# Rework of the first-projection weight load, the FFN convolution's seam between halves, DVE/Pool work placement and lane priorities, and the final add and store

A Trainium2 kernel in Tile, reviewed for correctness before it was run.

## The reference

~~~python
import math
import jax, jax.numpy as jnp
from jax import lax
import numpy as np
D_MODEL = 1024
BATCH = 1
SEQ = 1024
DEPTH = 1
D_MIX = D_MODEL
ATT_HEADS = 8
ATT_HEAD_DIM = 64
ATT_WIDTH = ATT_HEADS * ATT_HEAD_DIM
DILATED_GROUPS = ((128, 1), (512, 4), (2048, 16))
ATT_BLOCK = 128
MLSTM_HEADS = 4
MLSTM_HEAD_DIM = 128
MLSTM_WIDTH = MLSTM_HEADS * MLSTM_HEAD_DIM
MLSTM_CHUNK = 64
MLSTM_CONV = 4
D_FF = 2816
FFN_CONV = 3
EPS = 1e-6
PROJ_WIDTH = 3 * ATT_WIDTH + 4 * MLSTM_WIDTH + 2 * MLSTM_HEADS
SPLITS = (ATT_WIDTH, 2 * ATT_WIDTH, 3 * ATT_WIDTH,
          3 * ATT_WIDTH + MLSTM_WIDTH, 3 * ATT_WIDTH + 2 * MLSTM_WIDTH,
          3 * ATT_WIDTH + 3 * MLSTM_WIDTH, 3 * ATT_WIDTH + 4 * MLSTM_WIDTH,
          3 * ATT_WIDTH + 4 * MLSTM_WIDTH + MLSTM_HEADS)
kernel_name = "hymba_dilated_mlstm_convffn"
def _rmsnorm(x, w):
    xf = x.astype(jnp.float32)
    y = xf * lax.rsqrt(jnp.mean(xf * xf, axis=-1, keepdims=True) + EPS)
    return (y * w.astype(jnp.float32)).astype(x.dtype)
def _causal_dwconv(x, w, b):
    K = w.shape[0]
    S = x.shape[1]
    xp = jnp.pad(x, ((0, 0), (K - 1, 0), (0, 0)))
    y = b
    for j in range(K):
        y = y + xp[:, j:j + S, :] * w[j]
    return y
def _banded_attention(q, k, v, span):
    N, L, H, Dh = q.shape
    nb = -(-L // ATT_BLOCK)
    Lp = nb * ATT_BLOCK
    pad = ((0, 0), (0, Lp - L), (0, 0), (0, 0))
    def blocks(t):
        return jnp.pad(t.astype(jnp.float32), pad).reshape(N, nb, ATT_BLOCK, H, Dh)
    qb, kb, vb = blocks(q), blocks(k), blocks(v)
    def with_prev(t):
        prev = jnp.pad(t, ((0, 0), (1, 0), (0, 0), (0, 0), (0, 0)))[:, :-1]
        return jnp.concatenate([prev, t], axis=2)
    kk, vv = with_prev(kb), with_prev(vb)
    s = jnp.einsum('nbqhd,nbkhd->nbhqk', qb, kk) * (Dh ** -0.5)
    qi = jnp.arange(ATT_BLOCK)[:, None]
    kj = jnp.arange(2 * ATT_BLOCK)[None, :]
    dist = ATT_BLOCK + qi - kj
    key_pos = (jnp.arange(nb)[:, None, None] - 1) * ATT_BLOCK + kj[None]
    mask = (dist >= 0) & (dist <= span) & (key_pos >= 0)
    s = jnp.where(mask[None, :, None], s, -jnp.inf)
    m = jnp.max(s, axis=-1, keepdims=True)
    p = jnp.exp(s - m)
    den = jnp.sum(p, axis=-1, keepdims=True)
    o = jnp.einsum('nbhqk,nbkhd->nbqhd', p / den, vv).reshape(N, Lp, H, Dh)[:, :L]
    lse = (m + jnp.log(den))[..., 0].transpose(0, 1, 3, 2).reshape(N, Lp, H)[:, :L]
    return o, lse
def _dilated_attention(q, k, v):
    B, S, H, Dh = q.shape
    outs, lses = [], []
    for window, dil in DILATED_GROUPS:
        L = S // dil
        def to_sub(t):
            return t.reshape(B, L, dil, H, Dh).transpose(0, 2, 1, 3, 4).reshape(B * dil, L, H, Dh)
        o, lse = _banded_attention(to_sub(q), to_sub(k), to_sub(v), window // dil)
        outs.append(o.reshape(B, dil, L, H, Dh).transpose(0, 2, 1, 3, 4).reshape(B, S, H, Dh))
        lses.append(lse.reshape(B, dil, L, H).transpose(0, 2, 1, 3).reshape(B, S, H))
    wts = jax.nn.softmax(jnp.stack(lses, axis=0), axis=0)
    return jnp.sum(wts[..., None] * jnp.stack(outs, axis=0), axis=0)
def _mlstm_chunkwise(q, k, v, log_i, log_f):
    B, S, H, D = q.shape
    Lc = MLSTM_CHUNK
    nc = S // Lc
    def chunks(t):
        return t.reshape(B, nc, Lc, H, D).transpose(0, 3, 1, 2, 4)
    def chunks_g(t):
        return t.reshape(B, nc, Lc, H).transpose(0, 3, 1, 2)
    qc, kc, vc = chunks(q), chunks(k), chunks(v)
    li, lf = chunks_g(log_i), chunks_g(log_f)
    bcum = jnp.cumsum(lf, axis=-1)
    g = bcum[..., -1]
    a = g[..., None] - bcum + li
    def step(carry, xs):
        C, n, m = carry
        k_j, v_j, a_j, g_j = xs
        m_new = jnp.maximum(g_j + m, jnp.max(a_j, axis=-1))
        decay = jnp.exp(g_j + m - m_new)
        w = jnp.exp(a_j - m_new[..., None])
        C_new = decay[..., None, None] * C + jnp.einsum('bhs,bhsv,bhsk->bhvk', w, v_j, k_j)
        n_new = decay[..., None] * n + jnp.einsum('bhs,bhsk->bhk', w, k_j)
        return (C_new, n_new, m_new), (C, n, m)
    init = (jnp.zeros((B, H, D, D), jnp.float32), jnp.zeros((B, H, D), jnp.float32),
            jnp.zeros((B, H), jnp.float32))
    xs = (kc.transpose(2, 0, 1, 3, 4), vc.transpose(2, 0, 1, 3, 4),
          a.transpose(2, 0, 1, 3), g.transpose(2, 0, 1))
    _, (C_prev, n_prev, m_prev) = lax.scan(step, init, xs)
    C_prev = C_prev.transpose(1, 2, 0, 3, 4)
    n_prev = n_prev.transpose(1, 2, 0, 3)
    m_prev = m_prev.transpose(1, 2, 0)
    causal = jnp.tril(jnp.ones((Lc, Lc), dtype=bool))
    dmat = jnp.where(causal, bcum[..., :, None] - bcum[..., None, :] + li[..., None, :], -jnp.inf)
    inter_log = bcum + m_prev[..., None]
    m_t = jnp.maximum(inter_log, jnp.max(dmat, axis=-1))
    scores = jnp.einsum('bhctd,bhcsd->bhcts', qc, kc) * jnp.exp(dmat - m_t[..., None])
    inter = jnp.exp(inter_log - m_t)
    num = (jnp.einsum('bhcts,bhcsd->bhctd', scores, vc)
           + inter[..., None] * jnp.einsum('bhcvk,bhctk->bhctv', C_prev, qc))
    den = jnp.sum(scores, axis=-1) + inter * jnp.einsum('bhck,bhctk->bhct', n_prev, qc)
    h = num / jnp.maximum(jnp.abs(den), jnp.exp(-m_t))[..., None]
    return h.transpose(0, 2, 3, 1, 4).reshape(B, S, H, D)
def _hybrid_mixer(h, w_in, mlstm_conv_w, mlstm_conv_b, mlstm_i_bias, mlstm_f_bias,
                  att_out_norm_w, mlstm_out_norm_w, w_out):
    B, S, _ = h.shape
    proj = h @ w_in
    aq, ak, av, mq, mk, mv, mo, mig, mfg = jnp.split(proj, SPLITS, axis=-1)
    def att_heads(t):
        return t.reshape(B, S, ATT_HEADS, ATT_HEAD_DIM)
    att = _dilated_attention(att_heads(aq), att_heads(ak), att_heads(av))
    att = _rmsnorm(att, att_out_norm_w.reshape(ATT_HEADS, ATT_HEAD_DIM)).reshape(B, S, ATT_WIDTH)
    mqk = jax.nn.silu(_causal_dwconv(jnp.concatenate([mq, mk], axis=-1), mlstm_conv_w, mlstm_conv_b))
    mq, mk = jnp.split(mqk, 2, axis=-1)
    def ml_heads(t):
        return t.astype(jnp.float32).reshape(B, S, MLSTM_HEADS, MLSTM_HEAD_DIM)
    log_i = (mig + mlstm_i_bias).astype(jnp.float32)
    log_f = jax.nn.log_sigmoid((mfg + mlstm_f_bias).astype(jnp.float32))
    hm = _mlstm_chunkwise(ml_heads(mq), ml_heads(mk) * (MLSTM_HEAD_DIM ** -0.5), ml_heads(mv),
                          log_i, log_f)
    hm = _rmsnorm(hm, mlstm_out_norm_w.reshape(MLSTM_HEADS, MLSTM_HEAD_DIM)).reshape(B, S, MLSTM_WIDTH)
    hm = jax.nn.sigmoid(mo.astype(jnp.float32)) * hm
    y = jnp.concatenate([att, hm], axis=-1).astype(h.dtype)
    return y @ w_out
def _conv_ffn(h, w_ffn_up, ffn_conv_w, ffn_conv_b, w_ffn_down):
    u = _causal_dwconv(h @ w_ffn_up, ffn_conv_w, ffn_conv_b)
    gate, val = jnp.split(u, 2, axis=-1)
    return (jax.nn.silu(gate) * val) @ w_ffn_down
def setup_inputs(seed: int = 0) -> dict:
    key = jax.random.key(seed)
    ks = jax.random.split(key, 17)
    f32 = jnp.float32
    def nrm(k, shape, scale):
        return jax.random.normal(k, shape, f32) * scale
    def gain(k, shape):
        return 1.0 + 0.02 * jax.random.normal(k, shape, f32)
    f_bias = (jnp.linspace(3.0, 6.0, MLSTM_HEADS, dtype=f32)[None, :]
              + 0.1 * jax.random.normal(ks[5], (DEPTH, MLSTM_HEADS), f32))
    return {
        "x": jax.random.normal(ks[0], (BATCH, SEQ, D_MODEL), f32),
        "w_in": nrm(ks[1], (DEPTH, D_MODEL, PROJ_WIDTH), D_MODEL ** -0.5),
        "mlstm_conv_w": nrm(ks[2], (DEPTH, MLSTM_CONV, 2 * MLSTM_WIDTH), MLSTM_CONV ** -0.5),
        "mlstm_conv_b": nrm(ks[3], (DEPTH, 2 * MLSTM_WIDTH), 0.01),
        "mlstm_i_bias": nrm(ks[4], (DEPTH, MLSTM_HEADS), 0.1),
        "mlstm_f_bias": f_bias,
        "att_out_norm_w": gain(ks[6], (DEPTH, ATT_WIDTH)),
        "mlstm_out_norm_w": gain(ks[7], (DEPTH, MLSTM_WIDTH)),
        "w_out": nrm(ks[8], (DEPTH, D_MIX, D_MODEL), D_MIX ** -0.5),
        "mixer_norm_w": gain(ks[9], (DEPTH, D_MODEL)),
        "ffn_norm_w": gain(ks[10], (DEPTH, D_MODEL)),
        "w_ffn_up": nrm(ks[11], (DEPTH, D_MODEL, 2 * D_FF), D_MODEL ** -0.5),
        "ffn_conv_w": nrm(ks[12], (DEPTH, FFN_CONV, 2 * D_FF), FFN_CONV ** -0.5),
        "ffn_conv_b": nrm(ks[13], (DEPTH, 2 * D_FF), 0.01),
        "w_ffn_down": nrm(ks[14], (DEPTH, D_FF, D_MODEL), D_FF ** -0.5),
        "final_norm_w": gain(ks[15], (D_MODEL,)),
    }
def reference(x, w_in, mlstm_conv_w, mlstm_conv_b, mlstm_i_bias, mlstm_f_bias,
              att_out_norm_w, mlstm_out_norm_w, w_out, mixer_norm_w, ffn_norm_w,
              w_ffn_up, ffn_conv_w, ffn_conv_b, w_ffn_down, final_norm_w):
    h = x
    for layer in range(DEPTH):
        h = h + _hybrid_mixer(_rmsnorm(h, mixer_norm_w[layer]), w_in[layer],
                              mlstm_conv_w[layer], mlstm_conv_b[layer],
                              mlstm_i_bias[layer], mlstm_f_bias[layer],
                              att_out_norm_w[layer], mlstm_out_norm_w[layer], w_out[layer])
        h = h + _conv_ffn(_rmsnorm(h, ffn_norm_w[layer]), w_ffn_up[layer],
                          ffn_conv_w[layer], ffn_conv_b[layer], w_ffn_down[layer])
    return _rmsnorm(h, final_norm_w)
_first_inputs = setup_inputs
def setup_inputs(seed=0):
    import zlib
    import numpy as np
    out = dict(_first_inputs(seed))
    spreads = {}
    factors = {'mlstm_conv_b': 8.0,
     'mlstm_i_bias': 8.0,
     'att_out_norm_w': 4.533,
     'mlstm_out_norm_w': 8.0,
     'ffn_norm_w': 4.723,
     'ffn_conv_b': 8.0,
     'final_norm_w': 2.859}
    for name, (base, spread) in spreads.items():
        noise = np.random.default_rng([zlib.crc32(name.encode()), seed]).standard_normal(out[name].shape)
        drawn = base * np.exp(spread * noise) if base else spread * noise
        out[name] = __import__('jax').numpy.asarray(drawn.astype(out[name].dtype))
    for name, factor in factors.items():
        out[name] = (out[name] * factor).astype(out[name].dtype)
    return out
_narrow_inputs = setup_inputs
def setup_inputs(seed=0):
    out = dict(_narrow_inputs(seed))
    wider = {'mlstm_i_bias': 12.0,
     'att_out_norm_w': 3.13,
     'mlstm_out_norm_w': 3.37,
     'final_norm_w': 3.23}
    for name, times in wider.items():
        mean = out[name].mean()
        out[name] = (mean + times * (out[name] - mean)).astype(out[name].dtype)
    return out
_drawn_inputs = setup_inputs
def setup_inputs(seed=0):
    import zlib
    import numpy as np
    out = dict(_drawn_inputs(seed))
    spreads = {}
    factors = {}
    for name, (base, spread) in spreads.items():
        noise = np.random.default_rng([zlib.crc32(name.encode()), seed]).standard_normal(out[name].shape)
        drawn = base * np.exp(spread * noise) if base else spread * noise
        out[name] = __import__('jax').numpy.asarray(drawn.astype(out[name].dtype))
    for name, factor in factors.items():
        out[name] = (out[name] * factor).astype(out[name].dtype)
    return out
~~~

## The kernel before

This version passed the check below.

Parts that the change does not touch are left out, as marked.

~~~python
import math
from contextlib import ExitStack
import concourse.bass as bass
import concourse.tile as tile
from concourse import mybir
from concourse._compat import with_exitstack
F32 = mybir.dt.float32
F32R = mybir.dt.float32r
BF = mybir.dt.bfloat16
AF = mybir.ActivationFunctionType
OP = mybir.AluOpType
AX = mybir.AxisListType
S = 1024
D = 1024
NB = 8
DFF = 2816
NK = DFF // 128
EPS = 1e-6
NPAGE = 48
NBANK = 8
PGW = 1040
P_XN, P_FN, P_CW, P_CB, P_AW, P_MW, P_FW, P_FB, P_GB, P_N = (
    0, 8, 16, 48, 56, 60, 64, 64 + 132, 64 + 132 + 44, 64 + 132 + 52)
class Clock:
    SETS = {AF.Silu: 1, AF.Sigmoid: 2, AF.Ln: 3, AF.Exp: 0}
# ... lines 26 to 46 left out
    def ready(self, ap):
        return max(self.wr.get(c, 0.0) for c in self.cells(ap))
    def last(self, ap):
        return self.acc.get(ap.tensor.name, 0.0)
    def start(self, eng, cost, outs, ins, lat=0.13):
# ... lines 52 to 142 left out
INF = float("inf")
SLACK = 0.6
# ... lines 145 to 186 left out
def tile_hybrid_layer(ctx, tc, xT, x, w_t, w_v, w_g, w_o, w_uq, w_dq, params, fnw, c_id, c_att, c_sel,
                      c_rst, c_tri, out):
    nc = tc.nc
    clk = Clock()
    pe = Engine(clk, nc.tensor, "pe")
    act = Engine(clk, nc.scalar, "act")
    dve = Engine(clk, nc.vector, "dve")
    pool = Engine(clk, nc.gpsimd, "pool")
    consts = ctx.enter_context(tc.tile_pool(name="consts", bufs=1))
    pages = ctx.enter_context(tc.tile_pool(name="pages", bufs=NPAGE))
    small = ctx.enter_context(tc.tile_pool(name="small", bufs=4))
    dram = ctx.enter_context(tc.tile_pool(name="dram", bufs=1, space=bass.MemoryType.DRAM))
    parked = [dram.tile([128, 1024], F32, name=f"parked{i}") for i in range(8)]
    psum = ctx.enter_context(tc.tile_pool(name="psum", bufs=1, space=bass.MemoryType.PSUM))
    tsum = {p: dram.tile([DFF // 2, 512], F32, name=f"tsum{p}") for p in (4, 5, 6, 7)}
    usum = {p: dram.tile([DFF, 512], F32, name=f"usum{p}") for p in (3, 5, 6, 7)}
    hpark = [dram.tile([128, 1024], F32, name=f"hpark{i}") for i in range(8)]
# ... lines 204 to 207 left out
    def page(name, dt=F32):
        slot[0] = freep.pop(0)
        t = pages.tile([128, PGW], dt, tag="pg", name=name)
        clk.floor[t.tensor.name] = slot[0]
        return t
    def free(*ts):
        for t in ts:
            freep.append(clk.last(t))
    banks = [psum.tile([128, 512], F32, name=f"bank{i}") for i in range(NBANK)]
    clk.psum.update(t.tensor.name for t in banks)
    freeb.extend(banks)
    def bank(name=None):
        t = min(freeb, key=clk.last)
        freeb.remove(t)
        return t
    def freebank(t):
        freeb.append(t)
    def when(nd):
        tiles, pg, bk, cond, keep, kb = nd
        t = 0.0
        if cond is not None:
            c = cond()
            if not c:
                return INF
            if c is not True and isinstance(c, float):
                t = c
        for n, q, r in ((pg, freep, keep), (bk, freeb, kb)):
            if n:
                if n + r > len(q):
                    return INF
                t = max(t, q[n - 1] if q is freep else sorted(clk.last(b) for b in q)[n - 1])
        for a in tiles:
            t = max(t, clk.ready(a))
        return t
    lanes = Lanes(clk, when)
    lanes.free = lambda: (len(freep), len(freeb))
    def dma(dst, src):
        nc.sync.dma_start(dst, src)
        n = 512
        for d in dst.shape[1:]:
            n *= d
        t = max(clk.eng.get("dma", 1.7), clk.floor.get(dst.tensor.name, 0.0))
        clk.eng["dma"] = t + n / 358e3
        clk.acc[dst.tensor.name] = clk.eng["dma"] + 1.2
        for k in clk.cells(dst):
            clk.wr[k] = clk.eng["dma"] + 1.2
            clk.weng[k] = "dma"
    def f32(ap):
        return ap.bitcast(F32)
    def copy(out_, in_, scale=None):
        if clk.eng.get("act", 0.0) <= clk.eng.get("dve", 0.0):
            act.activation(out_, in_, AF.Copy, **({} if scale is None else {"scale": scale}))
        elif scale is None:
            dve.tensor_copy(out_, in_)
        else:
            dve.tensor_scalar(out_, in_, scale, None, op0=OP.mult)
    def mm3(o, lh, ll, rh, rl, start, stop):
        pe.matmul(o, lh, rh, start=start, stop=False)
        pe.matmul(o, lh, rl, start=False, stop=False)
        pe.matmul(o, ll, rh, start=False, stop=stop)
    hold = set()
    PB = 3.0
    class Feed:
        def __init__(self, units, ahead, reserve, wait=None):
            self.units, self.ahead, self.reserve, self.wait = units, ahead, reserve, wait
            self.raw, self.done = [], {}
            self.used = self.nf = self.ns = 0
        def start(self):
            lanes.add(self.load(), 1)
            lanes.add(self.split(), 2)
        def load(self):
            if self.wait is not None:
                yield need(cond=self.wait)
            for n, u in list(enumerate(self.units))[self.nf:]:
                yield need(pg=len(u), keep=self.reserve,
                           cond=lambda: n < self.used + self.ahead + 2 and len(self.raw) < 2)
                pgs = []
                self.fetch(n)
        def fetch(self, n):
            pgs = []
            for s in self.units[n]:
                t = page(f"wr{n}")
                dma(t[:, :s.shape[-1]], s)
                pgs.append(t)
            self.raw.append((n, pgs))
            self.nf = n + 1
        def split(self):
            for n, u in list(enumerate(self.units))[self.ns:]:
                yield need(cond=lambda: self.raw and n < self.used + self.ahead)
                yield need(*self.raw[0][1], pg=2 * len(u))
                self.split_next()
        def split_next(self):
            n, raws = self.raw.pop(0)
            res = []
            for raw, s in zip(raws, self.units[n]):
                w = s.shape[-1]
                hi = page(f"w{n}h", F32R)
                lo = page(f"w{n}l", F32R)
                copy(hi[:, :w], raw[:, :w])
                e = dve if hold or clk.eng.get("pool", 0.0) > clk.eng.get("dve", 0.0) + PB else pool
                e.tensor_tensor(lo[:, :w], raw[:, :w], f32(hi[:, :w]), op=OP.subtract)
                free(raw)
                res.append((hi, lo))
            self.done[n] = res
            self.ns = n + 1
        def get(self, n):
            self.used = n + 1
            return self.done.pop(n)
        def put(self, whl):
            for hi, lo in whl:
                free(hi, lo)
    def wneed(whl, **k):
        return need(*[t for p in whl for t in p], **k)
    units, plan = [], []
    def unit(kind, arg, src):
        units.append(src)
        plan.append((kind, arg))
    order = "m3 g0 g1 v0 m4 m5 v1 m6 m7 a0 h0 h1 h2 h3 a1 h4 h5 h6 h7"
    for o in order.split():
        n = int(o[1])
        if o[0] == "m":
            unit("ml", n, [w_t[n]])
        elif o[0] == "h":
            unit("att", n, [w_t[8 + n]])
        elif o[0] == "g":
            unit("g", n, [w_g[n, 0], w_g[n, 1]])
        elif o[0] == "v":
            unit("mv", n, [w_v[2 + n, 0], w_v[2 + n, 1]])
        else:
            unit("av", n, [w_v[n, 0], w_v[n, 1]])
    feed = Feed(units, 1, 6)
    pr = consts.tile([128, P_N], F32)
    ident = consts.tile([128, 128], F32)
    warm = page("warm", BF)
    dve.memset(warm[:, :512], 0.0)
    half = consts.tile([128, 8], F32)
    dve.memset(half, -0.5)
    lnk = consts.tile([128, 1], F32)
    dve.memset(lnk, math.log(128.0))
    selr = consts.tile([64, 512], F32R)
    tri = consts.tile([128, 128], F32)
    rn = consts.tile([128, 8], F32)
    ss = consts.tile([128, 8], F32)
    gn = consts.tile([128, 8, 8], F32)
    rcol = consts.tile([128, 8, 4], F32)
    icol = consts.tile([128, 8, 4], F32)
    tcol = consts.tile([128, 8, 4], F32)
    dec = consts.tile([128, 4, 8], F32)
    st2 = consts.tile([128, 8], F32)
    rs2 = consts.tile([128, 8], F32)
    st3 = consts.tile([128, 8], F32)
    xh = [page(f"xh{k}", F32R) for k in range(8)]
    xl = [page(f"xl{k}", F32R) for k in range(8)]
    w0 = [page(f"w0r{c}") for c in range(3)]
    w0h = [page(f"w0h{c}", F32R) for c in range(3)]
    w0l = [page(f"w0l{c}", F32R) for c in range(3)]
    raws = {}
    H = [slice(0, 512), slice(512, 1024)]
    def load_x(k, hf):
        if hf == 0:
            raws[k] = page("xr")
        dma(raws[k][:, H[hf]], xT[k * 128:(k + 1) * 128, H[hf]])
    def load_w0(k, n):
        sl = slice(k * 128, (k + n) * 128)
        for c in range(3):
            dma(w0[c][:, sl], w_t[c][:, sl])
    def load_nat(i):
        t = page("xnat")
        dma(t[:, :D], x[i * 128:(i + 1) * 128, :])
        raws["n", i] = t
    def split_x(k, hf):
        wn = pr[:, P_XN + k:P_XN + k + 1]
        xr = raws[k]
        act.activation(xh[k][:, H[hf]], xr[:, H[hf]], AF.Copy, scale=wn)
        dve.scalar_tensor_tensor(xl[k][:, H[hf]], xr[:, H[hf]], wn, f32(xh[k][:, H[hf]]), op0=OP.mult,
                                 op1=OP.subtract)
        if hf:
            free(raws.pop(k))
    def split_w0(k, n):
        sl = slice(k * 128, (k + n) * 128)
        for c in range(3):
            dve.tensor_copy(w0h[c][:, sl], w0[c][:, sl])
            pool.tensor_tensor(w0l[c][:, sl], w0[c][:, sl], f32(w0h[c][:, sl]), op=OP.subtract)
    def stat(i):
        t = raws.pop(("n", i))
        if i % 2:
            dve.tensor_tensor_reduce(out=t[:, :D], in0=t[:, :D], in1=t[:, :D], scale=1.0, scalar=0.0, op0=OP.mult,
                                     op1=OP.add, accum_out=ss[:, i:i + 1])
        else:
            act.activation(t[:, :D], t[:, :D], AF.Square, accum_out=ss[:, i:i + 1])
        free(t)
    warmp = bank("warm")
    for _ in range(10):
        pe.matmul(warmp, warm[:, :128], warm[:, :512], start=True, stop=True)
    freebank(warmp)
    free(warm)
    act.activation(ss, half, AF.Copy)
    acc0 = [[bank("p0") for _ in range(2)] for _ in range(3)]
    dma(pr, params)
    load_x(0, 0)
    load_w0(0, 1)
    load_x(0, 1)
    load_w0(1, 1)
    load_x(1, 0)
    load_x(1, 1)
    split_w0(0, 1)
    split_x(0, 0)
    split_x(0, 1)
    rst_pg = page("rst")
    rst = rst_pg[0:4, :S]
    for k in range(8):
        if k == 0:
            load_w0(2, 2)
            load_x(2, 0)
            load_x(2, 1)
        elif k + 2 < 8:
            if k == 2:
                load_w0(4, 4)
            load_x(k + 2, 0)
            load_x(k + 2, 1)
        if k == 4:
            feed.fetch(0)
            dma(ident, c_id)
            for i in range(4):
                load_nat(i)
        if k == 5:
            for i in range(4, 8):
                load_nat(i)
            sel_pg = page("sel")
            sel = sel_pg[:, :512]
            dma(sel, c_sel)
            dma(tri, c_tri)
            dma(rst, c_rst)
            matt = page("matt")
            dma(matt[:, :S], c_att)
        if k + 1 < 8:
            split_x(k + 1, 0)
            split_x(k + 1, 1)
        if k == 0:
            split_w0(1, 1)
        elif k == 1:
            split_w0(2, 2)
        elif k == 3:
            split_w0(4, 4)
        if k == 6:
            feed.split_next()
        if k >= 6:
            for i in range(4 * (k - 6), 4 * (k - 6) + 4):
                stat(i)
        ks = slice(k * 128, (k + 1) * 128)
        for hf in range(2):
            for n in range(3):
                for c in range(3):
                    pe.matmul(acc0[c][hf], (w0l if n == 1 else w0h)[c][:, ks], (xl if n == 2 else xh)[k][:, H[hf]],
                              start=k == 0 and n == 0, stop=k == 7 and n == 2)
    dve.tensor_scalar(ss, ss, 1.0 / D, EPS, op0=OP.mult, op1=OP.add)
    pool.tensor_tensor(rn, ss, half, op=OP.pow)
    free(*w0, *w0h, *w0l)
    R = page("R")
    def row_scale():
        yield need(rn, bk=1)
        pR = bank()
        for hf in range(2):
            yield need(R)
            for i in range(4):
                j = hf * 4 + i
                pe.transpose(pR[:, i * 128:(i + 1) * 128], rn[:, j:j + 1].to_broadcast([128, 128]), ident)
            act.activation(R[:, H[hf]], pR, AF.Copy)
        freebank(pR)
        flags.add("R")
    flags = set()
    lanes.add(row_scale(), 2.5)
    qk = {}
    FGB = 4
    HL = 3
    def fin_ready(ps, hf):
        if hf < len(ps) and "R" in flags:
            return max(clk.ready(ps[hf]), 1e-9)
        return False
    def ml_conv(c, ps):
        h, isk = divmod(c, 2)
        for hf in range(2):
# ... lines 490 to 494 left out
            freebank(ps[hf])
        ch = 4 * isk + h
        cw = lambda j: pr[:, P_CW + ch * 4 + j:P_CW + ch * 4 + j + 1]
        yield need(z)
        act.activation(a[:, :S], z[:, :S], AF.Identity, scale=cw(3), bias=pr[:, P_CB + ch:P_CB + ch + 1])
        for j in (2, 1, 0):
            sh = 3 - j
            yield need(a)
            dve.scalar_tensor_tensor(a[:, sh:S], z[:, :S - sh], cw(j), a[:, sh:S], op0=OP.mult, op1=OP.add)
        free(z)
        yield need(a)
        act.activation(a[:, :S], a[:, :S], AF.Silu)
        qk[c] = a
    for c in range(3):
        lanes.add(ml_conv(c, acc0[c]), 3)
    def setup():
        yield need(sel)
# ... lines 512 to 521 left out
    def evac_g(pc, i, p):
        if pc == 0:
            act.activation(sgv(i, 0, 260), p, AF.Sigmoid, scale=rn[:, i:i + 1])
        else:
            act.activation(sgv(i, 260, 512), p[:, :252], AF.Sigmoid, scale=rn[:, i:i + 1])
            act.activation(gn[:, i, :], p[:, 252:260], AF.Copy, scale=rn[:, i:i + 1])
    def evac_mv(pc, i, p):
        act.activation(va[2 * pc][:, i, 0:128], p[:, 0:128], AF.Copy, scale=rn[:, i:i + 1])
        act.activation(va[2 * pc + 1][:, i, 0:128], p[:, 128:256], AF.Copy, scale=rn[:, i:i + 1])
    def avv(pc, i):
        return av[pc][i // 2][:, :1024].rearrange("p (i h d) -> p i h d", i=2, h=4)[:, i % 2]
# ... lines 533 to 593 left out
    G = {}
    def gates():
        yield need(cond=lambda: ("g", 1) in flags)
        yield need(gn)
        gs = [small.tile([128, 8, 4], F32, name=f"g{n}", bufs=1) for n in "eult"]
# ... lines 599 to 688 left out
    def mlstm(h):
# ... lines 690 to 695 left out
        sq = small.tile([128, 8], F32, name="msq", bufs=2)
        Cp = None
        for hf in range(2):
# ... lines 699 to 703 left out
            ET = page("ET")
# ... lines 705 to 718 left out
            ST = page("ST")
# ... lines 720 to 731 left out
            for i, c in enumerate(cs):
# ... lines 733 to 740 left out
                if c < 7:
                    Cn = small.tile([128, 129], F32, name="mC", bufs=4)
# ... lines 743 to 759 left out
        dn = small.tile([128, 8], F32, name="mdn", bufs=2)
# ... lines 761 to 787 left out
    def stacks(h, ps):
# ... lines 789 to 800 left out
        A = slice(0, S)
# ... lines 802 to 812 left out
        den = small.tile([128, 8], F32, name="aden", bufs=4)
# ... lines 814 to 817 left out
    def scores():
        for h, pr_ in pairs:
# ... lines 820 to 822 left out
            for i in (2 * pr_, 2 * pr_ + 1):
# ... lines 824 to 826 left out
                if new:
                    Pg.append(page("P"))
                    P = Pg[-1][:, :n]
                else:
                    P = Pg[0][:, n - 128:2 * n - 128]
                nmx = small.tile([128, 3], F32, name="nmx", bufs=8)
# ... lines 833 to 859 left out
    def trans():
        for h, pr_ in pairs:
# ... lines 862 to 864 left out
            for t in range(pr_ + 1):
                yield need(P0, P1, bk=1, pg=1, cond=lambda: len(TT) + len(ev) < 4)
                p = bank("pT")
                T = page("PT", F32R)
# ... lines 869 to 886 left out
    def values():
        for h, pr_ in pairs:
# ... lines 889 to 893 left out
            for t in range(pr_ + 1):
                yield need(cond=lambda: (h, pr_, t) in TT)
                T = TT[h, pr_, t]
# ... lines 897 to 910 left out
    def fold(h, pr_, o):
        yield need(o)
        s_ = small.tile([64, 256], F32, name="osum", bufs=2)
# ... lines 914 to 923 left out
    def att_norm(g):
        yield need(OT[g], pg=2)
        ya[g] = page(f"ya{g}")
        ms = small.tile([128, 8, 2], F32, name="ams", bufs=2)
        dn = small.tile([128, 8, 2], F32, name="adn", bufs=2)
        hp_ = small.tile([128, 8, 2], F32, name="ahp", bufs=2)
# ... lines 930 to 1005 left out
    def output():
# ... lines 1007 to 1025 left out
        wo = [ofeed.get(2)]
        yield need(cond=lambda: 3 in ofeed.done)
        wo.append(ofeed.get(3))
        yield need(*[t for g in range(4) for t in yT["a", g]])
        yield need(pg=8, keep=2)
        flags.add("x2")
        hold.add("h2")
        for f in range(8):
            x2f.append(page(f"x2f{f}"))
        for i in range(8):
            for hf in range(2):
# ... lines 1037 to 1045 left out
    def rms(i, st, rs):
# ... lines 1047 to 1050 left out
        yield need(st)
        dve.tensor_scalar(st[:, i:i + 1], st[:, i:i + 1], 1.0 / D, EPS, op0=OP.mult, op1=OP.add)
        pool.tensor_tensor(rs[:, i:i + 1], st[:, i:i + 1], half[:, 0:1], op=OP.pow)
        yield need(rs)
    def h2(i, po):
        yield from add_h(i, 1, po)
        yield from rms(i, st2, rs2)
        yield need(pg=1)
        xn_ = page("xn2")
        dve.tensor_scalar(xn_[:, :D], hp[i][:, :D], rs2[:, i:i + 1], None, op0=OP.mult)
        ts = slice(i * 128, (i + 1) * 128)
        for g in range(2):
            yield need(xn_, bk=1)
            p = bank("ph2")
            for f in range(4):
                pe.transpose(p[:, f * 128:(f + 1) * 128], xn_[:, (g * 4 + f) * 128:(g * 4 + f + 1) * 128], ident)
            yield need(p)
            for f in range(4):
                ft = g * 4 + f
                wc = pr[:, P_FN + ft:P_FN + ft + 1]
                act.activation(x2f[ft][:, ts], p[:, f * 128:(f + 1) * 128], AF.Copy, scale=wc)
            freebank(p)
        free(xn_)
        store(hpark[i], hp[i][:, :S])
        free(hp[i])
        if i == 7:
            hold.discard("h2")
            flags.add("h2")
        half_ready[i] = max(clk.ready(x2f[7]), clk.ready(x2f[3]))
    lanes.add(project(), 10)
    lanes.add(output(), 11)
    fins = []
    NH = NK // 2
    LA = 5
    LU = 5
    NP = 4
    gate, gpage, gparked = {}, {}, set()
    gp = [dram.tile([128, 1024], F32, name=f"gp{k}") for k in range(NK)]
    L, U = slice(0, 512), slice(512, 1024)
    ADD, SUB = OP.add, OP.subtract
    def two(out_, a, b, op):
        end = {}
        for n in ("dve", "pool"):
            c = clk.cost(n, "tensor_tensor", [out_], [a, b], {})
            end[n] = clk.start(n, c, [out_], [a, b]) + c
        (pool if end["pool"] + 0.3 < end["dve"] else dve).tensor_tensor(out_, a, b, op=op)
    def split(t, src):
        copy(t[:, L], src)
        yield need(t[:, L])
        two(t[:, U], src, f32(t[:, L]), SUB)
    def blocks_ready(hf):
        r = [half_ready.get(i, INF) for i in range(4 * hf, 4 * hf + 4)]
        return max(r) if max(r) < INF else False
    xb = {}
    def x_block(p, f, src, wait, sums=(), done=()):
        yield need(pg=1, keep=2, cond=wait)
        t = page(f"xb{p}", F32R)
        for s_ in sums:
            two(*[s_[0](), s_[1](), s_[2]()], SUB)
        yield need(src())
        yield from split(t, src())
        xb.setdefault(p, {})[f] = t
        for d in done:
            free(d())
    def x_blocks():
        tmp = {}
        a, b = (lambda f: lambda: blocks_ready(0)), (lambda f: lambda: len(xb.get(2, ())) == 4 and blocks_ready(1))
        lo, up = (lambda f, h: lambda: x2f[f][:, h]), (lambda f, h: lambda: x2f[f + 4][:, h])
        tm = lambda f, h: lambda: tmp[f][:, h]
        for f in range(4):
            lanes.add(x_block(1, f, lo(f, L), a(f)), 2.0 + 0.01 * f)
            lanes.add(x_block(2, f, up(f, L), a(f)), 2.05 + 0.01 * f)
            lanes.add(x_block(3, f, up(f, U), b(f)), 2.1 + 0.01 * f)
        yield need(cond=lambda: len(xb.get(3, ())) == 4)
        for f in range(4):
            yield need(pg=1)
            tmp[f] = page("xt")
            then = (lambda q: lambda: len(xb.get(q, ())) == 4)
            lanes.add(x_block(6, f, tm(f, L), lambda: True,
                              ((lo(f, U), lo(f, U), lo(f, L)), (tm(f, L), up(f, U), lo(f, U)))), 2.2 + 0.01 * f)
            lanes.add(x_block(5, f, lo(f, U), then(6)), 2.3 + 0.01 * f)
            lanes.add(x_block(7, f, tm(f, U), then(5), ((tm(f, U), tm(f, L), lo(f, L)),)), 2.4 + 0.01 * f)
            lanes.add(x_block(4, f, up(f, L), (lambda f: lambda: f in xb.get(7, ()))(f),
                              ((up(f, L), up(f, L), tm(f, L)),),
                              tuple((lambda t: lambda: t)(t) for t in (x2f[f], x2f[f + 4], tmp[f]))), 2.4 + 0.01 * f)
    lanes.add(x_blocks(), 2.0)
    usteps = [(c, p) for c in range(NP) for p in (1, 2)] + [(c, 3) for c in range(NP)]
    usteps += [(c, p) for c in range(NP) for p in (6, 5, 7, 4)]
    usteps += [(c, p) for c in range(NP, NK) for p in (1, 2, 6, 5, 3, 7, 4)]
    uraw, Ub = {}, {}
    xdone = lambda: len(xb.get(4, ())) == 4
    uused = [0]
    def u_load():
        where = {1: w_uq[0, 0], 2: w_uq[0, 1], 4: w_uq[1, 1], **usum}
        yield need(cond=lambda: "x2" in flags)
        for n in range(0, len(usteps), 2):
            yield need(cond=lambda: n < uused[0] + LU + 2)
            yield need(pg=1, keep=3 if xdone() else 7)
            t = page("ur")
            for j in range(2):
                c, p = usteps[n + j]
                dma(t[:, (L, U)[j]], where[p][c * 128:(c + 1) * 128, :])
                uraw[n + j] = t
    def u_side():
        for n in range(len(usteps)):
            yield need(cond=lambda: n in uraw and n < uused[0] + LU)
            r = uraw.pop(n)
            src = r[:, (L, U)[n % 2]]
            yield need(src, pg=1, keep=1 if xdone() else 2)
            t = page("W", F32R)
            yield from split(t, src)
            if n % 2:
                free(r)
            Ub[n] = t
    lanes.add(u_load(), 1.3)
    lanes.add(u_side(), 2.5)
    ut, ua, q5, edges = {}, {}, {}, {}
    def conv_half(c, isv, hf, p, held=True):
        ch = c + isv * NK
        cw = lambda j: pr[:, P_FW + ch * 3 + j:P_FW + ch * 3 + j + 1]
        if hf == 0:
            yield need(pg=1)
            ua[c, isv] = page("ua")
            edges[c, isv] = small.tile([128, 2], F32, name="edge", bufs=8)
        else:
            yield need(cond=lambda: (c, isv, 0) in flags)
        a, edge = ua[c, isv], edges[c, isv]
        yield need(p)
        ah = a[:, H[hf]]
        act.activation(ah, p, AF.Identity, scale=cw(2), bias=pr[:, P_FB + ch:P_FB + ch + 1])
        yield need(a)
        for j in (1, 0):
            sh = 2 - j
            dve.scalar_tensor_tensor(ah[:, sh:], p[:, :512 - sh], cw(j), ah[:, sh:], op0=OP.mult, op1=OP.add)
        if hf == 0:
            dve.tensor_scalar(edge, p[:, 510:512], cw(0), None, op0=OP.mult)
            dve.scalar_tensor_tensor(edge[:, 0:1], p[:, 511:512], cw(1), edge[:, 0:1], op0=OP.mult, op1=OP.add)
        else:
            dve.tensor_add(ah[:, 0:2], ah[:, 0:2], edge)
        if held:
            freebank(p)
        flags.add((c, isv, hf))
        if hf == 0:
            return
        del ua[c, isv], edges[c, isv]
        yield need(a)
        if not isv:
            act.activation(a[:, :S], a[:, :S], AF.Silu)
            gate[c] = a
            return
        yield need(cond=lambda: c in gate)
        g = gate.pop(c)
        yield need(g)
        dve.tensor_mul(a[:, :S], a[:, :S], g[:, :S])
        free(g)
        yield need(a)
        store(gp[c], a[:, :S])
        free(a)
        gparked.add(c)
    def u_evac(c, p, b):
        if p == 1:
            yield need(b, pg=1)
            ut[c] = page("ut")
            act.activation(ut[c][:, L], b, AF.Copy)
            freebank(b)
            flags.add((c, "r"))
            return
        yield need(cond=lambda: (c, "r") in flags)
        t = ut[c]
        yield need(b, t)
        if p == 2:
            dve.tensor_tensor(b, b, t[:, L], op=ADD)
            flags.add((c, "C11"))
            yield from conv_half(c, 0, 0, b)
        elif p == 6:
            yield need(cond=lambda: (c, "C11") in flags)
            dve.tensor_tensor(t[:, L], t[:, L], b, op=SUB)
            freebank(b)
            flags.add((c, "u2"))
        elif p == 5:
            yield need(t, cond=lambda: (c, "u2") in flags and (c >= NP or (c, "C12") in flags))
            q5[c] = b
            if c < NP:
                dve.tensor_tensor(t[:, U], t[:, U], t[:, L], op=ADD)
                dve.tensor_tensor(t[:, U], t[:, U], b, op=SUB)
# ... lines 1236 to 1238 left out
            flags.add((c, "u4"))
        elif p == 3 and c < NP:
            act.activation(t[:, U], b, AF.Copy)
            freebank(b)
            flags.add((c, "C12"))
        elif p == 3:
            yield need(cond=lambda: (c, "u4") in flags)
            dve.tensor_tensor(b, b, t[:, U], op=ADD)
            flags.add((c, "C12"))
            yield from conv_half(c, 0, 1, b)
        elif p == 7:
            yield need(cond=lambda: (c, "u4") in flags)
            dve.tensor_tensor(t[:, L], t[:, L], b, op=ADD)
            freebank(b)
            b = q5.pop(c)
            dve.tensor_tensor(b, b, t[:, L], op=SUB)
            flags.add((c, "C22"))
            yield from conv_half(c, 1, 1, b)
        else:
            yield need(cond=lambda: (c, "C22") in flags)
            dve.tensor_tensor(b, b, t[:, L], op=SUB)
            yield need(cond=lambda: ((c, 0, 1) if c < NP else (c, "C12")) in flags)
            free(t)
            yield from conv_half(c, 1, 0, b)
    def store(dst, src):
        nc.sync.dma_start(dst, src)
        n = 512
        for d in src.shape[1:]:
# ... lines 1267 to 1301 left out
    seq = [(1, ((0, 0, ADD), (0, 1, SUB), (1, 0, ADD), (1, 1, SUB))), (5, ((0, 1, ADD), (1, 1, ADD))),
           (6, ((0, 1, ADD), (1, 0, SUB), (1, 1, ADD))), (2, ((0, 0, ADD),)), (7, ((1, 0, SUB), (1, 1, ADD))),
           (4, ((1, 0, ADD),)), (3, ((0, 1, ADD),))]
    whole = {2: (0, 0), 7: (1, 1), 4: (1, 0), 3: (0, 1)}
    steps = [(p, k) for p, _ in seq for k in range(NH)]
    Ab, Bb, braw = {}, {}, {}
    used = [0]
    def reload_gates():
        for k in range(NK):
            yield need(pg=1, keep=6, cond=lambda: "ending" in flags and k in gparked
                       and k < used[0] + 7)
            t = page(f"g{k}")
            dma(t[:, :S], gp[k])
            gpage[k] = t
    def a_side():
        for n, (p, k) in enumerate(steps):
            yield need(cond=lambda: n < used[0] + LA and "ending" in flags and k in gpage
                       and (p == 1 or k + NH in gpage))
            g, g2 = gpage[k], gpage.get(k + NH)
            yield need(g, *([] if p == 1 else [g2]), pg=1, keep=2)
            t = page("A", F32R)
            src = {1: g[:, L], 2: g2 and g2[:, L], 3: g2 and g2[:, L], 4: g2 and g2[:, U]}.get(p, g[:, U])
            if p == 5:
                two(src, src, g2[:, U], OP.subtract)
            elif p == 6:
                two(src, g[:, L], src, OP.subtract)
            elif p == 7:
                two(g2[:, L], g2[:, L], src, OP.subtract)
                two(src, g2[:, U], src, OP.subtract)
            yield need(src)
            yield from split(t, src)
            if p == 7:
                free(g)
            elif p == 3:
                free(g2)
            Ab[n] = t
    def b_load():
        where = {1: w_dq[0, 0], 2: w_dq[1, 0], 3: w_dq[1, 1], **tsum}
        for n, (p, k) in enumerate(steps):
            yield need(pg=1, keep=3, cond=lambda: n < used[0] + LA + 2 and "ending" in flags)
            t = page("br")
            dma(t[:, L], where[p][k * 128:(k + 1) * 128, :])
            braw[n] = t
    def b_side():
        for n, (p, k) in enumerate(steps):
            yield need(cond=lambda: n in braw and n < used[0] + LA)
            r = braw.pop(n)
            yield need(r[:, L], pg=1, keep=1)
            t = page("B", F32R)
# ... lines 1351 to 1353 left out
    def downward():
        for s, (p, to) in enumerate(seq):
            n = s * NH
            parts = [[k] for k in range(NH)]
            if s == len(seq) - 1:
                parts = [[k] for k in range(NH - LA)] + [list(range(NH - LA, NH))]
            yield need(bk=4, cond=lambda: n in Ab and n in Bb)
            bs = [bank("pD") for _ in range(4)]
            for ks_ in parts:
                for k in ks_:
                    yield need(cond=lambda: n + k in Ab and n + k in Bb)
                    yield need(Ab[n + k], Bb[n + k])
                for j in range(4):
                    ts = slice(j * 128, (j + 1) * 128)
                    lo = slice(512 + j * 128, 512 + (j + 1) * 128)
                    for k in ks_:
                        a, b = Ab[n + k], Bb[n + k]
                        mm3(bs[j], a[:, ts], a[:, lo], b[:, L], b[:, U], k == 0, k == NH - 1)
                    if ks_[-1] == NH - 1:
                        lanes.add(add_d(j, bs[j], to, whole.get(p)), 3)
                    yield need()
                for k in ks_:
                    free(Ab.pop(n + k), Bb.pop(n + k))
                    used[0] = n + k + 1
    def add_d(j, p, to, done):
        yield need(p, cond=lambda: all(4 * th + j in hq for th, _, _ in to))
        yield need(*[hq[4 * th + j] for th, _, _ in to])
        for th, hf, op in to:
            i = 4 * th + j
            dve.tensor_tensor(hq[i][:, H[hf]], hq[i][:, H[hf]], p, op=op)
        freebank(p)
        if done is None:
            return
        th, hf = done
        i = 4 * th + j
        yield need(hq[i], pg=2)
        if i not in outs:
            outs[i] = page("fo")
            halves[i] = 0
        junk = page("sq")
        h_ = H[hf]
        act.activation(junk[:, h_], hq[i][:, h_], AF.Square, accum_out=(st2, st3)[hf][:, i:i + 1])
        dve.tensor_mul(outs[i][:, h_], hq[i][:, h_], fins[0][:, h_])
        free(junk)
        halves[i] += 1
        if halves[i] == 2:
            yield need(st2, st3)
            ic = slice(i, i + 1)
            dve.scalar_tensor_tensor(st2[:, ic], st2[:, ic], EPS * D, st3[:, ic], op0=OP.add, op1=OP.add)
            pool.tensor_tensor(rs2[:, ic], st2[:, ic], half[:, 0:1], op=OP.pow)
            yield need(rs2)
            o = outs[i]
            dve.tensor_scalar(o[:, H[0]], o[:, H[0]], rs2[:, ic], None, op0=OP.mult)
            act.activation(o[:, H[1]], o[:, H[1]], AF.Copy, scale=rs2[:, ic])
            for h_ in H:
                nc.sync.dma_start(out[i * 128:(i + 1) * 128, h_], o[:, h_])
            free(o)
    outs, halves = {}, {}
    lanes.add(upward(), 10)
    lanes.add(downward(), 11)
    lanes.add(reload_gates(), 1)
    lanes.add(reload_h(), 1.05)
    lanes.add(b_load(), 1.1)
    lanes.add(a_side(), 4)
    lanes.add(b_side(), 4.1)
    lanes.run()
def _consts():
    import numpy as np
    ident = np.eye(128, dtype=np.float32)
    q = np.arange(128)[:, None]
    xx = np.arange(1024)[None, :]
    d = 896 + q - xx
    c = ((d >= 0) & (d <= 128)).astype(np.int64) + ((d >= 0) & (d <= 512) & (d % 4 == 0)) + ((d >= 0) & (d % 16 == 0))
    att = 8 * np.where(c > 0, np.log(np.maximum(c, 1)), -1e30).astype(np.float32)
# ... lines 1428 to 1435 left out
def _lay_out(i):
# ... lines 1437 to 1446 left out
    for h in range(4):
        ts.append(tu(w[:, 1536 + h * 128:1536 + (h + 1) * 128]))
        ts.append(tu(w[:, 2048 + h * 128:2048 + (h + 1) * 128]))
    for h in range(8):
        ts.append(tu(np.concatenate([w[:, h * 64:(h + 1) * 64], w[:, 512 + h * 64:512 + (h + 1) * 64]], 1)))
    w_t = np.stack(ts)
    w_v = np.stack([nu(w[:, 1024:1280]), nu(w[:, 1280:1536]), nu(w[:, 2560:2816]), nu(w[:, 2816:3072])])
    w_g = np.stack([nu(w[:, 3072:3332]), nu(w[:, 3332:3592])])
# ... lines 1455 to 1467 left out
    p[:, P_FW:P_FW + 132] = a["ffn_conv_w"][0].reshape(3, 44, 128).transpose(2, 1, 0).reshape(128, 132)
    p[:, P_FB:P_FB + 44] = a["ffn_conv_b"][0].reshape(44, 128).T
    p[:, P_GB:P_GB + 4] = a["mlstm_i_bias"][0]
    p[:, P_GB + 4:P_GB + 8] = a["mlstm_f_bias"][0]
    fnw = np.broadcast_to(a["final_norm_w"][None, :], (128, 1024))
    ident, att, sel, rst, tri = _consts()
    d = dict(xT=x.T, x=x, w_t=w_t, w_v=w_v, w_g=w_g, w_o=w_o, w_uq=w_uq, w_dq=w_dq, params=p, fnw=fnw,
             c_id=ident, c_att=att, c_sel=sel, c_rst=rst, c_tri=tri)
    return {n: np.ascontiguousarray(v) for n, v in d.items()}
def kernel(**inputs):
# ... lines 1478 to 1481 left out
    for name, a in _lay_out(inputs).items():
        arrays[f"in_{name}_dram"] = a
        args.append(nc.dram_tensor(f"in_{name}_dram", a.shape, mybir.dt.from_np(a.dtype),
                                   kind="ExternalInput").ap())
    args.append(nc.dram_tensor("out_0_dram", (S, D), F32, kind="ExternalOutput").ap())
# ... lines 1487 to 1491 left out
~~~

## The change

The change shortens the start, the middle and the tail of the layer. The first three projection weight blocks arrive as strided three-block DMAs, the first of them on the scalar queue, and are split into short-lived high and low pages. The FFN convolution lets its taps run two columns past the first half instead of keeping a separate edge tile, and early taps wait until all the input blocks exist. Residual splits stay on VectorE until then, down-projection adds yield to the operand splits, and the output store is divided 640/384 over two queues.

~~~diff
--- before.py
+++ after.py
@@ -240,10 +240,10 @@
             t = max(t, clk.ready(a))
         return t
     lanes = Lanes(clk, when)
     lanes.free = lambda: (len(freep), len(freeb))
-    def dma(dst, src):
-        nc.sync.dma_start(dst, src)
+    def dma(dst, src, by=None):
+        (by or nc.sync).dma_start(dst, src)
         n = 512
         for d in dst.shape[1:]:
             n *= d
         t = max(clk.eng.get("dma", 1.7), clk.floor.get(dst.tensor.name, 0.0))
@@ -357,21 +357,19 @@
     rs2 = consts.tile([128, 8], F32)
     st3 = consts.tile([128, 8], F32)
     xh = [page(f"xh{k}", F32R) for k in range(8)]
     xl = [page(f"xl{k}", F32R) for k in range(8)]
-    w0 = [page(f"w0r{c}") for c in range(3)]
-    w0h = [page(f"w0h{c}", F32R) for c in range(3)]
-    w0l = [page(f"w0l{c}", F32R) for c in range(3)]
+    w0, w0k = {}, {}
     raws = {}
     H = [slice(0, 512), slice(512, 1024)]
     def load_x(k, hf):
         if hf == 0:
             raws[k] = page("xr")
         dma(raws[k][:, H[hf]], xT[k * 128:(k + 1) * 128, H[hf]])
-    def load_w0(k, n):
-        sl = slice(k * 128, (k + n) * 128)
-        for c in range(3):
-            dma(w0[c][:, sl], w_t[c][:, sl])
+    def load_w0(k, n, by=None):
+        w0[k] = page(f"w0r{k}")
+        dma(w0[k][:, :384 * n].rearrange("p (c j) -> p c j", c=3),
+            w_t[0:3, :, k * 128:(k + n) * 128].rearrange("c p j -> p c j"), by)
     def load_nat(i):
         t = page("xnat")
         dma(t[:, :D], x[i * 128:(i + 1) * 128, :])
         raws["n", i] = t
@@ -383,47 +381,52 @@
                                  op1=OP.subtract)
         if hf:
             free(raws.pop(k))
     def split_w0(k, n):
-        sl = slice(k * 128, (k + n) * 128)
-        for c in range(3):
-            dve.tensor_copy(w0h[c][:, sl], w0[c][:, sl])
-            pool.tensor_tensor(w0l[c][:, sl], w0[c][:, sl], f32(w0h[c][:, sl]), op=OP.subtract)
+        raw, hi, lo = w0.pop(k), page(f"w0h{k}", F32R), page(f"w0l{k}", F32R)
+        w = slice(0, 384 * n)
+        dve.tensor_copy(hi[:, w], raw[:, w])
+        dve.tensor_tensor(lo[:, w], raw[:, w], f32(hi[:, w]), op=OP.subtract)
+        free(raw)
+        for j in range(n):
+            w0k[k + j] = [[t[:, (c * n + j) * 128:(c * n + j + 1) * 128] for c in range(3)] for t in (hi, lo)]
+            w0k[k + j].append((hi, lo) if j == n - 1 else ())
     def stat(i):
         t = raws.pop(("n", i))
         if i % 2:
             dve.tensor_tensor_reduce(out=t[:, :D], in0=t[:, :D], in1=t[:, :D], scale=1.0, scalar=0.0, op0=OP.mult,
                                      op1=OP.add, accum_out=ss[:, i:i + 1])
         else:
             act.activation(t[:, :D], t[:, :D], AF.Square, accum_out=ss[:, i:i + 1])
         free(t)
+    dma(pr, params, nc.scalar)
+    load_w0(0, 1, nc.scalar)
     warmp = bank("warm")
     for _ in range(10):
         pe.matmul(warmp, warm[:, :128], warm[:, :512], start=True, stop=True)
     freebank(warmp)
     free(warm)
     act.activation(ss, half, AF.Copy)
     acc0 = [[bank("p0") for _ in range(2)] for _ in range(3)]
-    dma(pr, params)
     load_x(0, 0)
-    load_w0(0, 1)
     load_x(0, 1)
     load_w0(1, 1)
     load_x(1, 0)
     load_x(1, 1)
+    load_w0(2, 2)
     split_w0(0, 1)
     split_x(0, 0)
     split_x(0, 1)
+    split_w0(1, 1)
     rst_pg = page("rst")
     rst = rst_pg[0:4, :S]
     for k in range(8):
         if k == 0:
-            load_w0(2, 2)
             load_x(2, 0)
             load_x(2, 1)
         elif k + 2 < 8:
-            if k == 2:
-                load_w0(4, 4)
+            if k in (2, 4):
+                load_w0(k + 2, 2)
             load_x(k + 2, 0)
             load_x(k + 2, 1)
         if k == 4:
             feed.fetch(0)
@@ -442,28 +445,24 @@
             dma(matt[:, :S], c_att)
         if k + 1 < 8:
             split_x(k + 1, 0)
             split_x(k + 1, 1)
-        if k == 0:
-            split_w0(1, 1)
-        elif k == 1:
-            split_w0(2, 2)
-        elif k == 3:
-            split_w0(4, 4)
+        if k in (0, 2, 4):
+            split_w0(k + 2, 2)
         if k == 6:
             feed.split_next()
         if k >= 6:
             for i in range(4 * (k - 6), 4 * (k - 6) + 4):
                 stat(i)
-        ks = slice(k * 128, (k + 1) * 128)
+        wh, wl, last = w0k.pop(k)
         for hf in range(2):
             for n in range(3):
                 for c in range(3):
-                    pe.matmul(acc0[c][hf], (w0l if n == 1 else w0h)[c][:, ks], (xl if n == 2 else xh)[k][:, H[hf]],
+                    pe.matmul(acc0[c][hf], (wl if n == 1 else wh)[c], (xl if n == 2 else xh)[k][:, H[hf]],
                               start=k == 0 and n == 0, stop=k == 7 and n == 2)
+        free(*last)
     dve.tensor_scalar(ss, ss, 1.0 / D, EPS, op0=OP.mult, op1=OP.add)
     pool.tensor_tensor(rn, ss, half, op=OP.pow)
-    free(*w0, *w0h, *w0l)
     R = page("R")
     def row_scale():
         yield need(rn, bk=1)
         pR = bank()
@@ -1092,9 +1091,9 @@
         end = {}
         for n in ("dve", "pool"):
             c = clk.cost(n, "tensor_tensor", [out_], [a, b], {})
             end[n] = clk.start(n, c, [out_], [a, b]) + c
-        (pool if end["pool"] + 0.3 < end["dve"] else dve).tensor_tensor(out_, a, b, op=op)
+        (pool if xdone() and end["pool"] + 0.3 < end["dve"] else dve).tensor_tensor(out_, a, b, op=op)
     def split(t, src):
         copy(t[:, L], src)
         yield need(t[:, L])
         two(t[:, U], src, f32(t[:, L]), SUB)
@@ -1162,38 +1161,40 @@
             if n % 2:
                 free(r)
             Ub[n] = t
     lanes.add(u_load(), 1.3)
-    lanes.add(u_side(), 2.5)
-    ut, ua, q5, edges = {}, {}, {}, {}
+    lanes.add(u_side(), 2.07)
+    ut, ua, q5 = {}, {}, {}
     def conv_half(c, isv, hf, p, held=True):
         ch = c + isv * NK
         cw = lambda j: pr[:, P_FW + ch * 3 + j:P_FW + ch * 3 + j + 1]
+        cb = pr[:, P_FB + ch:P_FB + ch + 1]
         if hf == 0:
             yield need(pg=1)
             ua[c, isv] = page("ua")
-            edges[c, isv] = small.tile([128, 2], F32, name="edge", bufs=8)
         else:
             yield need(cond=lambda: (c, isv, 0) in flags)
-        a, edge = ua[c, isv], edges[c, isv]
+        a = ua[c, isv]
         yield need(p)
-        ah = a[:, H[hf]]
-        act.activation(ah, p, AF.Identity, scale=cw(2), bias=pr[:, P_FB + ch:P_FB + ch + 1])
-        yield need(a)
-        for j in (1, 0):
-            sh = 2 - j
-            dve.scalar_tensor_tensor(ah[:, sh:], p[:, :512 - sh], cw(j), ah[:, sh:], op0=OP.mult, op1=OP.add)
         if hf == 0:
-            dve.tensor_scalar(edge, p[:, 510:512], cw(0), None, op0=OP.mult)
-            dve.scalar_tensor_tensor(edge[:, 0:1], p[:, 511:512], cw(1), edge[:, 0:1], op0=OP.mult, op1=OP.add)
+            act.activation(a[:, L], p, AF.Identity, scale=cw(2), bias=cb)
+            act.activation(a[:, 512:514], half[:, 0:2], AF.Identity, scale=0.0, bias=cb)
+            yield need(a, cond=lambda: c >= NP or xdone())
+            for sh in (1, 2):
+                dve.scalar_tensor_tensor(a[:, sh:512 + sh], p, cw(2 - sh), a[:, sh:512 + sh], op0=OP.mult, op1=OP.add)
         else:
-            dve.tensor_add(ah[:, 0:2], ah[:, 0:2], edge)
+            act.activation(a[:, 514:S], p[:, 2:], AF.Identity, scale=cw(2), bias=cb)
+            dve.scalar_tensor_tensor(a[:, 512:514], p[:, 0:2], cw(2), a[:, 512:514], op0=OP.mult, op1=OP.add)
+            yield need(a)
+            for sh in (1, 2):
+                dve.scalar_tensor_tensor(a[:, 512 + sh:S], p[:, :512 - sh], cw(2 - sh), a[:, 512 + sh:S], op0=OP.mult,
+                                         op1=OP.add)
         if held:
             freebank(p)
         flags.add((c, isv, hf))
         if hf == 0:
             return
-        del ua[c, isv], edges[c, isv]
+        del ua[c, isv]
         yield need(a)
         if not isv:
             act.activation(a[:, :S], a[:, :S], AF.Silu)
             gate[c] = a
@@ -1369,9 +1370,9 @@
                     for k in ks_:
                         a, b = Ab[n + k], Bb[n + k]
                         mm3(bs[j], a[:, ts], a[:, lo], b[:, L], b[:, U], k == 0, k == NH - 1)
                     if ks_[-1] == NH - 1:
-                        lanes.add(add_d(j, bs[j], to, whole.get(p)), 3)
+                        lanes.add(add_d(j, bs[j], to, whole.get(p)), 4.5)
                     yield need()
                 for k in ks_:
                     free(Ab.pop(n + k), Bb.pop(n + k))
                     used[0] = n + k + 1
@@ -1379,8 +1380,10 @@
         yield need(p, cond=lambda: all(4 * th + j in hq for th, _, _ in to))
         yield need(*[hq[4 * th + j] for th, _, _ in to])
         for th, hf, op in to:
             i = 4 * th + j
+            if done != (0, 1):
+                yield need(cond=lambda: max(clk.eng["dve"] - 1.5, 1e-9))
             dve.tensor_tensor(hq[i][:, H[hf]], hq[i][:, H[hf]], p, op=op)
         freebank(p)
         if done is None:
             return
@@ -1402,12 +1405,13 @@
             dve.scalar_tensor_tensor(st2[:, ic], st2[:, ic], EPS * D, st3[:, ic], op0=OP.add, op1=OP.add)
             pool.tensor_tensor(rs2[:, ic], st2[:, ic], half[:, 0:1], op=OP.pow)
             yield need(rs2)
             o = outs[i]
-            dve.tensor_scalar(o[:, H[0]], o[:, H[0]], rs2[:, ic], None, op0=OP.mult)
-            act.activation(o[:, H[1]], o[:, H[1]], AF.Copy, scale=rs2[:, ic])
-            for h_ in H:
-                nc.sync.dma_start(out[i * 128:(i + 1) * 128, h_], o[:, h_])
+            a, b = slice(0, 640), slice(640, D)
+            dve.tensor_scalar(o[:, a], o[:, a], rs2[:, ic], None, op0=OP.mult)
+            act.activation(o[:, b], o[:, b], AF.Copy, scale=rs2[:, ic])
+            nc.sync.dma_start(out[i * 128:(i + 1) * 128, a], o[:, a])
+            nc.scalar.dma_start(out[i * 128:(i + 1) * 128, b], o[:, b])
             free(o)
     outs, halves = {}, {}
     lanes.add(upward(), 10)
     lanes.add(downward(), 11)
~~~

## The check

The check is the build for the chip, then a run in the instruction-level simulator with its race detector on. The run must end, and the outputs must be finite and agree with the reference within bounds. The ways it can end:

A. it passes
B. a data race: two accesses to the same memory (SBUF, PSUM or DRAM) that nothing orders, a PSUM bank conflict among them
C. a semaphore race: a wait that different increments can meet, or an increment or clear that is not ordered with a wait and can change what the wait sees
D. deadlock or hang: instructions wait on each other for ever, whether the build finds the cycle, the simulator stops, or the run times out
E. NaN or inf turns up in an output or on the way
F. wrong values: finite, but they differ from the reference by more than the check allows
G. a read of memory that was never written or still holds another tile's data, or an access out of bounds
H. the build refuses the kernel: no space, an operand or instruction that the hardware rules do not allow, or a check of the builder such as low-precision accumulation
I. the chip stops the program with an error

## The review, before the run

**First weights: layout.** `load_w0` fills `[:, :384*n]` as `p (c j)` with `c=3`, so block c starts at column `c*n*128`. `split_w0` slices `(c * n + j) * 128`, the same address. The widest use is 768 columns of a 1040-column page. The DRAM view `c p j -> p c j` gives the same `[128, 3, 128n]` shape.

Keys: 0, 1 and 2 are loaded before the loop, 4 and 6 at k = 2 and 4. Splits are 0 and 1 before the loop, then 2, 4, 6 at k = 0, 2, 4. `w0k.pop(k)` therefore always finds its entry. Each entry is hi list, lo list and a tuple, which matches `wh, wl, last`.

**First weights: lifetime.** `free(raw)` follows both readers. `(hi, lo)` goes only with `j == n - 1`, after that k's matmuls. Counting from 48, the free list falls to about 14 at k = 5 and stands at 27 after the loop. The lowest point is well above zero.

**Scalar-queue DMAs.** `pr` and the first weights are ordinary tile writes, so Tile orders their readers. The final stores cover columns 0:640 and 640:1024, which are disjoint. Both halves of `o` exist because `halves[i] == 2`.

**Convolution arithmetic.** In half 0, ACT writes `a[:, L]` and sets `a[:, 512:514]` to `0 * -0.5 + cb`. The sh=1 tap writes 1:513 and the sh=2 tap writes 2:514. Column 512 thus gets `cw1*p[511] + cw0*p[510]`, and column 513 gets `cw0*p[511]`, exactly what the old edge tile held.

In half 1, ACT writes 514:1024 from `p[:, 2:]` (510 columns). DVE adds `cw2*p[0:2]` into 512:514. The taps then cover 513: with 511 inputs and 514: with 510. Every column gets one bias, and every column from 2 on gets three taps. Half 1 is emitted only after `(c, isv, 0) in flags`, so 512:514 is initialised first even for `isv`, where half 1's bank arrives first. In-place operands have equal ranges for output and in1.

**Banks under the new wait.** `c >= NP or xdone()` makes up to four p=2 banks wait. `xdone` needs the x blocks, which take no bank themselves but need h2, whose transposes take `bk=1`. Four banks remain for output and h2. Later one q5 bank joins the held ones, leaving three. For p=4, `xb[4]` already exists, so that call passes at once.

**Pages under the new priority: least trusted.** `u_side` now runs at 2.07, ahead of x blocks 3, 6, 5, 7 and 4. Before `xb[7]`, the x2f pages (8), five block sets (20), `xt` (4), `ut` (4) and `ua` (4) make 40. Five W pages and two raw pages would make 47, while an x block needs three free. The guard is `u_load`'s `keep=7`, which stops raw loads below eight free pages, while `upward` keeps consuming W pages. The outcome depends on the lane scheduler's modelled times, part of which is not visible. The old version had the same ceiling with a kinder priority. A stall here would show at build.

**`two` and `xdone`.** `xdone` is assigned before `lanes.run()`, and no generator calls `two` before its first yield. A false value only selects VectorE.

**`add_d` interleaving.** Adds can now interleave between lanes, and sums commute apart from rounding. Finalising needs earlier contributions emitted first. The closest pair is p=7's (1,0) subtract and p=4's (1,0) completion, with a whole 11-step pass between them. Both lanes have priority 4.5 and p=7's is older. The condition always returns a positive float, so it cannot block for ever. The (0,1) completion skips the wait, but its other contributors are p=1, 5 and 6, several passes earlier.

**Hardware rules.** Each DVE instruction has at most one PSUM tensor input. All operands in the change start at partition 0. Pool gets no PSUM operand from the change. The F32R low parts are still written by a subtract into an F32R tile, as elsewhere. Numerics change only by summation order at the seam columns.

A 0.83, B 0.02, C 0.01, D 0.06, E 0.01, F 0.03, G 0.01, H 0.02, I 0.01

Forecast: A

## The result

The version passed the check. It also gave the right result on a Trainium2 chip.

## Which parts matter

Each of these was run through the same check:

- the change without its part at lines 1166 to 1189 (from `lanes.add(u_side(), 2.5)`) of the kernel before: passed the check

## Why

The check passed, so each risky place below held in this build. The reasons come from the printed lines. The lane scheduler itself is largely left out.

**Seam of the FFN convolution.** Half 0 now writes past its own 512 columns. ACT first lays the bias into the two extra columns with `act.activation(a[:, 512:514], half[:, 0:2], AF.Identity, scale=0.0, bias=cb)`. The tap loop then adds over `a[:, sh:512 + sh]`, so column 512 collects `cw(1)*p[511]` and `cw(0)*p[510]`, and column 513 collects `cw(0)*p[511]`. The removed `edge` tile held exactly these terms.

Half 1 starts its ACT write at `a[:, 514:S]` from `p[:, 2:]`, which is 510 columns on each side. It adds the unshifted tap `cw(2)` into 512:514 with `p[:, 0:2]`. Every column gets one bias and its taps once.

Two slips would have broken this:
- Starting the half-1 ACT write at 512 would erase the carried terms and give wrong values.
- Taking the zero-scaled input from an unwritten page would be a read of memory that was never written or still holds another tile's data. The tile `half` is safe because `dve.memset(half, -0.5)` wrote it.

The order of the halves comes from `(c, isv, 0) in flags`. For the value side, step 7 (half 1) precedes step 4 (half 0) in `usteps`, so half 1 waits there. Tile then orders the accesses on `a` as they were emitted.

**The new wait.** `cond=lambda: c >= NP or xdone()` holds at most four banks, for c = 0 to 3. `xdone` depends on the x blocks, which take pages and no banks. The transposes in `h2` that feed them have the other four banks to draw on. The printed lines show no path from the wait back to itself through banks.

**Pages.** With `u_side` at 2.07, W pages compete ahead of the last two tiles of x block 2 (2.07, where `u_side` was added first, and 2.08) and of x blocks 3 to 7. The `keep=7` in `u_load` and `keep=2` in `u_side` limit this before `xdone`. The successful build shows that the order chosen did not stall. How many pages were spare is not shown.

**First weights.** Source and destination both run p, c, j, and the slice `(c * n + j) * 128` addresses the layout the DMA wrote. A count in code order gives a low of 14 free pages in trip k = 5 and 27 after the loop. Freeing `(hi, lo)` on the first j of a pair instead of the last would have counted as free two pages that the next trip still reads; `free` only adds times to `freep`, so the page count would have been wrong.

**Down-projection sums.** The new `yield need(cond=...)` sits before each add of a lane, except in the step that completes (0,1), so lanes may now interleave there. Which step finalises a block is fixed by `whole`; nothing printed counts the contributions. No printed condition forces step 7's subtract on (1,0) to be emitted before step 4 finalises (1,0). What separates them is a pass of 11 k steps and the lane order, whose code is not printed. A swap would have squared and scaled an incomplete sum.

The condition is always a truthy float, because of `max(..., 1e-9)`, so it cannot read as false.

**Final store.** The ranges 0:640 and 640:1024 are disjoint. Each is stored after the engine that scaled it, and both follow `halves[i] == 2`.

**The run with a part left out.** With the old `edge` form, the old priority 2.5 and no `xdone` wait, the rest of the change passed too. The seam rewrite and the priority are therefore not needed for correctness, and the other parts do not rest on them. That run does not separate the priority from the wait. Other priorities or thresholds: not run.

## On a chip

This version also gave the right result on a Trainium2 chip, so for that run the chip agreed with the simulator. One chip rule the new taps must keep is on the Trainium skill's PSUM page: a VectorE instruction with two PSUM tensor inputs reads the second as zeros without an error. By the code, each tap reads `p` and the SBUF page `a`, so at most one input is in PSUM.

## The review in hindsight

The forecast was right. The deciding steps were the column count at the seam ("The sh=1 tap writes 1:513 and the sh=2 tap writes 2:514", then 514:1024 for the half-1 ACT write) and the bank count under the new wait, which found no cycle. The page count for the first projection, 14 then 27, also agrees with a recount.

One statement is too strong. "Numerics change only by summation order at the seam columns" conflicts with the review's own `add_d` paragraph, where interleaved lanes may reorder the residual sums as well. This is rounding only and did not matter.

The page pressure under priority 2.07 was rightly called the least trusted place, and the review said openly that its outcome hung on modelled times. For the (1,0) pair it relied on spacing and lane age rather than on a condition. That is all the printed code offers.

## What to carry to other kernels

When a separate edge tile is replaced by writing past a half, list for every seam column which instruction initialises it and which taps add to it, and check that the second half's overwrite starts beyond the carried columns. When a wait is added to a lane that holds a PSUM bank, count the held banks and follow what the condition needs until it is clear that the chain does not need them. When a yield is put between accumulations, check what forces the last contribution to come before the step that finalises the sum.
